# A change to a kernel

A Trainium2 kernel in raw Bass. Each change is traced through the code before it is run; then its result is given, and at the end why.

## The inputs

From the reference program:

~~~python
D_MODEL = 1024
BATCH = 1
SEQ = 256
DEPTH = 2
MIX_WIDTH = D_MODEL
MLA_HEADS = 8
MLA_V = (MIX_WIDTH // 2) // MLA_HEADS
MLA_NOPE = 64
MLA_ROPE = 32
MLA_Q_LORA = D_MODEL // 4
MLA_KV_LORA = D_MODEL // 8
FOX_HEADS = 8
FOX_HEAD_DIM = (MIX_WIDTH // 2) // FOX_HEADS
FOX_W = FOX_HEADS * FOX_HEAD_DIM
IN_SPLITS = (MLA_Q_LORA, MLA_KV_LORA, MLA_ROPE, FOX_W, FOX_W, FOX_W, FOX_HEADS)
IN_COLS = sum(IN_SPLITS)
Q_BLOCK = 128
ROPE_THETA = 10000.0
D_FF = D_MODEL * 7 // 2
N_EXPERTS = 8
TOP_K = 2
EPS = 1e-6
DEPTH_2 = 1
HEAD_DIM = 64
RWKV_HEADS = 8
RWKV_DIM = RWKV_HEADS * HEAD_DIM
LORA_W = 64
LORA_A = 64
LORA_G = 128
RWKV_COLS = 3 * RWKV_DIM + LORA_W + LORA_A + LORA_G
ATTN_PATTERNS = ((128, 1), (512, 4), (2048, 16))
ATTN_HEADS_PER_GROUP = 4
ATTN_HEADS = ATTN_HEADS_PER_GROUP * len(ATTN_PATTERNS)
ATTN_DIM = ATTN_HEADS * HEAD_DIM
ATTN_COLS = 3 * ATTN_DIM
ATTN_OUT_DIM = ATTN_HEADS_PER_GROUP * HEAD_DIM
ROT_DIM = HEAD_DIM // 4
ROPE_THETA_2 = 500000.0
def setup_inputs(seed=0):
    out = dict(first_inputs(seed))
    for name, value in second_inputs(seed + 1).items():
        if name != "x":
            out[name + "_2"] = value
    return out
def setup_inputs(seed=0):
    import zlib
    import numpy as np
    out = dict(_drawn_inputs(seed))
    spreads = {}
    factors = {'q_norm_g': 3.171,
     'norm1_g_2': 2.999,
     'a_gate0_2': 2.722,
     'gn_w_2': 25.458,
     'gn_b_2': 22.396,
     'q_norm_g_2': 6.99,
     'k_norm_g_2': 8.0,
     'b_merge_2': 6.474,
     'b_router_group_2': 33.715,
     'b_router_expert_2': 38.968,
     'norm2_g_2': 7.449}
    for name, (base, spread) in spreads.items():
        noise = np.random.default_rng([zlib.crc32(name.encode()), seed]).standard_normal(out[name].shape)
        drawn = base * np.exp(spread * noise) if base else spread * noise
        out[name] = jnp.asarray(drawn.astype(out[name].dtype))
    for name, factor in factors.items():
        out[name] = (out[name] * factor).astype(out[name].dtype)
    return out
~~~

## The kernel

This version passes the check below. Parts that the changes do not touch are left out, as marked.

~~~python
import itertools
from contextlib import ExitStack, nullcontext
import numpy as np
import concourse.bass as bass
from concourse import mybir
ALU = mybir.AluOpType
ACT = mybir.ActivationFunctionType
F32 = mybir.dt.float32
I32 = mybir.dt.int32
AX = mybir.AxisListType.X
P = 128
D = 1024
# ... lines 13 to 16 left out
RING, LATE, EXTRA = 14, 2, 4
HEADS = 8
HD = 64
# ... lines 20 to 23 left out
def vector_columns():
# ... lines 25 to 31 left out
    at, out = 0, {}
    for name, n in cols:
        out[name] = slice(at, at + n)
        at += n
    return out, at
def table_columns():
    cols = [("ident", 128), ("ones", 128), ("heads2", 128), ("tri", 128), ("rot2", 128),
            ("freq1", 1), ("freq2", 1), ("causal", 128), ("iota", 128), ("eps", 1), ("row", 1)]
    at, out = 0, {}
    for name, n in cols:
        out[name] = slice(at, at + n)
        at += n
    return out, at
STRICT, INCL, UNIT, RESET = slice(768, 832), slice(832, 896), slice(896, 960), slice(960, 1216)
# ... lines 46 to 54 left out
TAB, NTAB = table_columns()
# ... lines 56 to 58 left out
    def up(self, k=1):
        self.count += k
        return self.sem, k
    def at(self, n):
        return self.sem, n + self.base
    def last(self):
        return self.sem, self.base + self.count
# ... lines 66 to 77 left out
        self.ordered, self.skipped = 0, 0
# ... lines 79 to 90 left out
    def load(self, sp, j, turn=0):
        p = self.order[j % self.slots]
        at = turn * self.n + (self.first + j)
# ... lines 94 to 119 left out
        at = self.starts[j % len(self.starts)]
# ... lines 121 to 129 left out
    def load(self, sp, j, turn=0):
# ... lines 131 to 141 left out
        at = (self.turned + turn) * (16 * self.per) + 16 * (j // len(self.arrived) + 1)
        eng.wait_ge(self.arrived[j % len(self.arrived)], at)
        return self.place(j)
    def done(self, j, turn=0):
        return self.used, (self.turned + turn) * self.n + (j + 1)
SHARED = {"turned_ready": "flip_out",
          "logits_done": "chain_done", "logits_out": "mid_out",
          "final_ready": "chain_done", "final_used": "mid_out", "rounds_over": "exp_done",
          "squares_added": "row_done", "o_squared": "rot_done", "fin_arrived": "ada_arrived", "y_final": "xg_ready",
# ... lines 151 to 157 stand in the diff
          "rows_arrived": "x_arrived", "sums_stored": "ada_arrived", "rows_mixed": "kk_step", "rows_turned": "z_done",
          "rows_added": "z_out"}
class Core:
    def __init__(self, nc, ctx, dram):
        self.nc, self.dram = nc, dram
        self.counters, self.family = {}, ""
# ... lines 164 to 211 left out
    def t(self, name):
        return self.tab[:, TAB[name]]
def spread(ap, n):
    return ap.unsqueeze(1).broadcast_to([ap.shape[0], n, ap.shape[1]])
# ... lines 216 to 218 left out
    def link(ins):
        ins.then_inc(*sig.up())
        eng.wait_ge(*sig.last())
# ... lines 222 to 226 left out
def dve_modulation(k, dve, loads, slots, l, c_row, product, link, first=0):
# ... lines 228 to 246 left out
def stage_setup(k, loads, nxt, side):
    nc = k.nc
    small = k.counter("small_arrived")
    act_step = k.counter("act_step")
# ... lines 251 to 253 left out
    with nc.Block() as block:
        @block.sync
        def _(sp):
# ... lines 257 to 267 left out
            side.head(sp)
        @block.scalar
        def _(act):
            act.wait_ge(*small.at(32))
            nc.scalar.activation(c_row, c_row, ACT.Silu).then_inc(*act_step.up())
# ... lines 273 to 284 left out
        def _(dve):
            link = linker(dve, k.counter("dve_step"))
            dve.wait_ge(*act_step.at(1))
# ... lines 288 to 290 left out
            dve_bias(k, 0, slice(0, 2 * ADA_FIRST), link)
            dve_amp(k, 0, 0, link)
    k.close()
class Norms:
    def __init__(self, k, square, groups, bank, lead="ones", count=None):
        self.k, self.square, self.groups, self.bank = k, square, groups, bank
        self.sq_ready, self.sum_ready = k.counter("squares_ready"), k.counter("sums_ready")
        self.var_ready, self.root_ready = k.counter("var_ready"), k.counter("root_ready")
    def act_squares(self, act):
        at = 0
# ... lines 301 to 304 left out
        k, at = self.k, 0
# ... lines 306 to 320 left out
    def act_root(self, act):
        n = len(self.groups)
        act.wait_ge(*self.var_ready.at(n))
        self.k.nc.scalar.activation(self.k.rstd[:, 0:n, :], self.k.rstd[:, 0:n, :], ACT.Sqrt)\
            .then_inc(*self.root_ready.up())
class StreamNorm:
    def __init__(self, k, bank):
        self.k, self.bank = k, bank
        self.square_ready, self.square_used = k.counter("square_ready"), k.counter("square_used")
        self.root_ready, self.scaled = k.counter("root_ready"), k.counter("scaled")
# ... lines 331 to 358 left out
    def act_root(self, act, width=D):
        self.k.nc.scalar.activation(self.k.rstd[:, 0, :], self.bank[:, 0:T], ACT.Sqrt, scale=1.0 / width,
                                    bias=self.k.t("eps")).then_inc(*self.root_ready.up())
    def dve_inverse(self, dve, link):
        dve.wait_ge(*self.root_ready.at(1))
# ... lines 364 to 368 left out
    def act_shift(self, act, dst, shift):
        for t in range(DT):
            act.wait_ge(*self.scaled.at(t + 1))
            self.k.nc.scalar.activation(dst[:, t, :], dst[:, t, :], ACT.Identity, bias=shift[:, t:t + 1])\
                .then_inc(*self.k.counter("h_ready").up())
class TokenNorm(StreamNorm):
    def pe_sums(self, pe):
        rstd, last = self.k.rstd, 1 + (DT - 1) % 2
# ... lines 377 to 386 left out
    def act_token_root(self, inverse):
        self.k.nc.scalar.activation(inverse, self.bank[:, 0:TT], ACT.Sqrt, scale=1.0 / D, bias=self.k.t("eps"))\
            .then_inc(*self.root_ready.up())
# ... lines 390 to 398 left out
def stage_mixer(k, l, loads, nxt, norm, nxt_norm, side=None):
    nc = k.nc
    S = k.counter
    dve_step, act_step = S("dve_step"), S("act_step")
    tile_done, tile_out = S("tile_done"), S("tile_out")
    with ExitStack() as ctx:
# ... lines 405 to 409 left out
        cos, sin = sb("cos", [P, T]), sb("sin", [P, T])
# ... lines 411 to 416 left out
        sq = score[:, 0, 0:3 * T].rearrange("p (t n) -> p t n", t=3)
# ... lines 418 to 431 left out
        with nc.Block() as block:
            @block.sync
            def _(sp):
                sp.dma_start(k.posi[:, :], k.dram["pos1"].partition_broadcast(P)).then_inc(*S("small_arrived").up(16))
                if side is not None:
# ... lines 437 to 439 left out
                    for j in range(side.slots, 2 * side.slots):
                        side.load(sp, j)
# ... lines 442 to 445 left out
                if side is not None:
                    for j in range(2 * side.slots, side.n):
                        side.load(sp, j)
                    for j in range(10, loads.n):
                        sp.wait_ge(*side.done(side.n - side.slots + j - 10))
# ... lines 451 to 461 left out
            def _(pe):
                def product(n):
# ... lines 464 to 483 left out
                    elif kind == "key":
                        mm = nc.tensor.matmul(b[0:64, 0:T], w[:, i * HD:(i + 1) * HD], ckv[:, 0, :], start=True,
# ... lines 486 to 490 left out
                def latent_sums():
                    for g, tiles in enumerate(((0, 1), (2,))):
                        pe.wait_ge(*lat_squares.at(tiles[-1] + 1))
                        for t in tiles:
                            mm = nc.tensor.matmul(lat_sums[:, g * T:(g + 1) * T], k.t("ones"), sq[:, t, :],
# ... lines 496 to 507 left out
            def _(act):
# ... lines 509 to 512 left out
                if side is not None:
                    act.wait_ge(*S("ada_arrived").at(16))
                    a(ada_c, ada_c, ACT.Silu).then_inc(*act_step.up())
                for n, (kind, j, i) in enumerate(items):
# ... lines 517 to 524 left out
                    elif j < 2:
                        if n < 3:
                            a(sq[:, n, :], b[:, 0:T], ACT.Square).then_inc(*lat_squares.up())
                        a((cq[:, 0, :], cq[:, 1, :], ckv[:, 0, :], misc[:, :])[n], b[:, 0:T], ACT.Copy)\
                            .then_inc(*tile_out.up())
                    elif j < 8:
                        dst, h0, scale = (qf, 2, HD ** -0.5) if j < 4 else (kf, 6, 1.0)
# ... lines 532 to 537 left out
                    if n == 1:
                        act.wait_ge(*S("angle_ready").at(1))
                        a(sin[:, :], sin[:, :], ACT.Sin)
# ... lines 541 to 544 left out
                    if n == 7:
                        act.wait_ge(*forget_step.at(1))
                        a(e, e, ACT.Exp, scale=-1.0).then_inc(*act_step.up())
                        act.wait_ge(*act_step.last())
                        a(e, e, ACT.Ln, bias=1.0).then_inc(*forget_step.up())
            @block.vector
            def _(dve):
                v = nc.vector
                link = linker(dve, dve_step)
                def modulation(*js):
                    if side is not None:
                        if js[0] == 0:
                            dve.wait_ge(*act_step.at(1))
                        dve_modulation(k, dve, side, js, l, ada_c, ada_product, link, ADA_FIRST)
                if l:
                    norm.dve_inverse(dve, link)
                norm.dve_scale(k.hT, k.amp[:, l, 0, :], norm.scaled)
                dve.wait_ge(*S("small_arrived").at(16))
                dve_angles(k, link, cos, sin, scratch[:, 0, :], scratch[:, 1, :], k.t("freq1"))
# ... lines 564 to 590 left out
                for i in range(5):
                    if i < 4:
                        dve.wait_ge(*tile_out.at(10 + 2 * i))
                        swapped, x = (qm[rows, 2 * i:2 * i + 2, :] for rows in (slice(96, 128), slice(64, 96)))
                        turned = scratch[64:96, 3:5, :]
                        link(v.tensor_tensor(turned, swapped, spread(sin[96:128, :], 2), ALU.mult))
                        link(v.tensor_tensor(x, x, spread(cos[64:96, :], 2), ALU.mult))
# ... lines 598 to 600 left out
                    else:
                        turned, own = scratch[64:96, 3, :], scratch[64:96, 4, :]
                        link(v.tensor_tensor(turned, misc[96:128, :], sin[96:128, :], ALU.mult))
                        link(v.tensor_tensor(own, misc[64:96, :], cos[64:96, :], ALU.mult))
                        v.tensor_tensor(km[64:96, :, :], spread(own, HEADS), spread(turned, HEADS), ALU.add)
                if side is not None:
                    dve_bias(k, l, slice(2 * ADA_FIRST, 2 * (ADA_FIRST + ADA_LATE)), link)
# ... lines 608 to 611 left out
        sq = score[:, 0, :].rearrange("p (t n) -> p t n", t=DT)
        causal_attention(k, ((qm, km, vm, 96), (qf, kf, vf, 97)), score[:, 1, :], pT, sums, gains, sq, oT)
# ... lines 614 to 617 left out
        with nc.Block() as block:
# ... lines 619 to 622 left out
            def _(pe):
                for n in range(DT):
# ... lines 625 to 632 left out
                    if n == 0:
                        for t in range(DT):
                            mm = nc.tensor.matmul(group_sums[:, t // 4, :], k.t("ones"), sq[:, t, :], start=(t == 0),
# ... lines 636 to 666 left out
def dve_angles(k, link, cos, sin, a, r, freq):
# ... lines 668 to 675 left out
    link(v.tensor_scalar(sin[:, :], a, 3.1415925, -3.1415925, ALU.min, ALU.max))
    link(v.tensor_scalar(r, sin[:, :], -1.0, None, ALU.mult))
    link(v.tensor_tensor(r, r, sin[:, :], ALU.max))
    link(v.tensor_scalar(cos[:, :], r, -1.0, float(np.pi / 2), ALU.mult, ALU.add))
def causal_attention(k, kinds, prob, pT, sums, gains, sq, oT):
    nc = k.nc
    S = k.counter
# ... lines 683 to 685 left out
    prob_ready, turn_done, turn_out = S("prob_ready"), S("turn_done"), S("turn_out")
# ... lines 687 to 692 left out
    with nc.Block() as block:
        @block.tensor
        def _(pe):
# ... lines 696 to 707 left out
            def turn(u):
                _, qb, _ = units[u]
                pe.wait_ge(*prob_ready.at(u + 1))
                if u >= 1:
                    pe.wait_ge(*turn_out.at(u))
# ... lines 713 to 716 left out
                mm.then_inc(*turn_done.up())
            def values(u):
                kind, qb, h0 = units[u]
                v = kinds[kind][2]
                pe.wait_ge(*turn_out.at(u + 1))
                if u >= 2:
                    pe.wait_ge(*o_squared.at(u - 1))
                for i in range(4):
                    half, h = 64 * (i % 2), h0 + i
                    for kb in range(qb + 1):
                        mm = nc.tensor.matmul(k.bank[6 + u % 2][half:half + 64, (i // 2) * P:(i // 2) * P + P],
                                              v[:, kb, h * HD:(h + 1) * HD], turned[u % 2][:, kb, i, :],
# ... lines 729 to 743 left out
        def _(act):
            def exponents(u):
                _, qb, _ = units[u]
                if u >= 2:
                    act.wait_ge(*turn_done.at(u - 1))
# ... lines 749 to 755 left out
            def turned_out(u):
                _, qb, _ = units[u]
                act.wait_ge(*turn_done.at(u + 1))
# ... lines 759 to 763 left out
                last.then_inc(*turn_out.up())
            def squares(u):
# ... lines 766 to 768 left out
                nc.scalar.activation(sq[:, t0:t0 + 2, qb * P:(qb + 1) * P],
# ... lines 770 to 781 left out
        def _(dve):
            v = nc.vector
            link = linker(dve, S("dve_step"))
            def masked(u):
                _, qb, _ = units[u]
                for b in range(2):
                    dve.wait_ge(*scores_done.at(2 * u + b + 1))
                    diagonal = pairs[u % 2][b][:, :, qb * P:(qb + 1) * P]
                    link(v.tensor_tensor(diagonal, diagonal, spread(k.t("causal"), 2), ALU.add))
# ... lines 791 to 818 left out
def stage_dense(k, l, loads, nxt, norm, nxt_norm):
    nc = k.nc
    S = k.counter
# ... lines 822 to 824 left out
    with ExitStack() as ctx:
# ... lines 826 to 835 left out
        side = Loads(side_ring, own + 24, 3)
        with nc.Block() as block:
            @block.sync
            def _(sp):
                sp.dma_start(c_row[:, :], k.dram["c_row"].partition_broadcast(P))\
                    .then_inc(*S("small_arrived").up(16))
                side.head(sp)
# ... lines 843 to 845 left out
                for j in range(loads.slots, loads.n):
                    loads.load(sp, j)
                    done = j - loads.slots + 1
                    for i in range((done - 1) * 25 // 28, done * 25 // 28):
                        side.load(sp, side.slots + i)
# ... lines 851 to 856 left out
            def _(act):
# ... lines 858 to 860 left out
                nc.scalar.activation(c_row[:, :], c_row[:, :], ACT.Silu).then_inc(*S("act_step").up())
# ... lines 862 to 907 left out
            def _(dve):
                link = linker(dve, S("dve_step"))
                norm.dve_inverse(dve, link)
                norm.dve_scale(k.hT, k.amp[:, l, 1, :], norm.scaled)
                for c in range(FFN_CHUNKS):
# ... lines 913 to 919 left out
                    if c == 0:
                        dve.wait_ge(*S("act_step").at(1))
                    for j in range(2 * c, 2 * c + 2):
                        first = ADA_FIRST + ADA_LATE if j < own else -own
                        dve_modulation(k, dve, side, range(j, j + 1), l if j < own else l + 1, c_row[:, :],
                                       product[:, :], link, first)
                dve_bias(k, l, slice(2 * (ADA_FIRST + ADA_LATE), 48), link)
                dve_bias(k, l + 1, slice(0, 48), link)
# ... lines 928 to 937 left out
def stage_route(k, m, norm_gain, shift, norm, loads=None):
    nc = k.nc
    S = k.counter
    E, W, R = m.experts, m.width, m.router_cols
    dve_step, pe_step, act_step = S("dve_step"), S("pe_step"), S("act_step")
# ... lines 943 to 946 left out
    first = slice(0, max(1, P // W))
    def col(name, n=None):
        return small[name][:, :, :] if n is None else small[name][:, :, 0:n]
    with nc.Block() as block:
# ... lines 951 to 956 left out
        def _(act):
# ... lines 958 to 960 left out
            for n in range(4):
                tok, q = n // 2, n % 2
                act.wait_ge(*S("turn_done").at(n + 1))
# ... lines 964 to 970 left out
        def _(pe):
# ... lines 972 to 978 left out
            for n in range(4):
# ... lines 980 to 989 left out
                mm.then_inc(*S("turn_done").up())
# ... lines 991 to 1000 left out
        def _(dve):
# ... lines 1002 to 1004 left out
            norm.dve_scale(k.hT, norm_gain, S("h_ready") if shift is None else norm.scaled)
# ... lines 1006 to 1009 left out
            iota = spread(k.t("iota")[:, 0:E], TT)
# ... lines 1011 to 1017 left out
                link(v.tensor_reduce(col("at"), idx, AX, ALU.min))
                link(v.tensor_tensor(hot, iota[:, :, 0:n], col("at").broadcast_to([P, TT, n]), ALU.is_equal))
                if rest is not None:
                    link(v.scalar_tensor_tensor(rest, hot, 2 * NEG, src, ALU.mult, ALU.add))
            if m.grouped:
# ... lines 1023 to 1025 left out
                link(v.tensor_tensor(gl, logit[:, :, 0:G], spread(bias[:, 0:G], TT), ALU.add))
# ... lines 1027 to 1043 left out
                v.tensor_scalar(col("at"), col("m1"), 0.0, None, ALU.mult).then_inc(*S("logit_step").up())
# ... lines 1045 to 1056 left out
    iota, idx, at = spread(k.t("iota")[:, 0:n], TT), small["idx"][:, :, 0:n], small["at"][:, :, :]
# ... lines 1058 to 1065 left out
class TokenRoute:
    def __init__(self, k, m, norm):
        S = k.counter
# ... lines 1069 to 1114 left out
    def dve(self, dve, link, picks):
# ... lines 1116 to 1118 left out
        dve.wait_ge(*self.norm.root_ready.at(1))
# ... lines 1120 to 1140 left out
        iota = spread(k.t("iota")[:, 0:E], TT)
# ... lines 1142 to 1147 left out
        v.tensor_scalar(col["at"], col["m1"], 0.0, None, ALU.mult).then_inc(*self.logit_step.up())
# ... lines 1149 to 1172 left out
def pick_slots(k, m, experts, link):
    W, n = m.width, experts.stop - experts.start
    for t in range(TT):
        own = m.pick[:, t, experts.start * W:experts.stop * W].rearrange("p (e w) -> p e w", e=n)
        last = k.nc.vector.tensor_tensor(own, spread(k.t("iota")[:, 1:W + 1], n), spread_last(m.place[:, t, experts], W),
# ... lines 1178 to 1182 left out
def pick_rest(k, m, first, link):
    pick_slots(k, m, slice(first, m.experts), link)
    k.nc.vector.memset(m.pick[:, :, m.experts * m.width:m.experts * m.width + P], 0.0)\
        .then_inc(*k.counter("picks_ready").up())
def gate_slots(k, m, dve):
    batches = m.experts * m.width // m.block // 4
    for t in range(TT):
        if t > 0 and m.gated[t] is m.gated[0]:
            dve.wait_ge(*k.counter("turn_done").at(t * batches))
# ... lines 1192 to 1195 left out
def gate_turns(k, m, pe, t, banks):
    B, batches = m.block, m.experts * m.width // m.block // 4
    pe.wait_ge(*k.counter("mask_ready").at(t + 1))
    for b in range(batches):
        n = t * batches + b
        if n >= len(banks):
            pe.wait_ge(*k.counter("turn_out").at(n - len(banks) + 1))
# ... lines 1203 to 1205 left out
        mm.then_inc(*k.counter("turn_done").up())
def gate_out(k, m, act, t, banks):
    B, batches = m.block, m.experts * m.width // m.block // 4
    for b in range(batches):
        n = t * batches + b
        act.wait_ge(*k.counter("turn_done").at(n + 1))
        k.nc.scalar.activation(m.gate_t[0:B, 4 * b:4 * b + 4, t * P:(t + 1) * P],
                               banks[n % len(banks)][0:B, :].rearrange("p (g n) -> p g n", g=4), ACT.Copy)\
            .then_inc(*k.counter("turn_out").up())
# ... lines 1215 to 1234 left out
class BlockWork:
    def __init__(self, k, m, loads, looped):
        S = k.counter
# ... lines 1238 to 1281 left out
    def pe_down(self, pe, g, j):
        w = self.loads.ready(pe, j, g).rearrange("p (f n) -> p f n", f=2)
        for f2 in range(2):
            n = 2 * (j - 32) + f2
            for r in range(self.blocks):
                for q in range(QUADS):
                    mm = self.k.nc.tensor.matmul(self.sum_bank[r][q * TILE:(q + 1) * TILE, :],
                                                 self.m.turned[:, r, n * TILE:(n + 1) * TILE],
                                                 w[:, f2, q * T:(q + 1) * T],
                                                 start=(j == 32 and f2 == 0 and r != 1),
                                                 stop=(j == 45 and f2 == 1), skip_group_check=True)
        mm.then_inc(self.loads.used, 1)
    def pe_expert(self, pe, g, gates, last):
# ... lines 1295 to 1311 left out
        if gates:
            pe.wait_ge(*k.counter("turn_out").at(1))
# ... lines 1314 to 1325 left out
    def act_expert(self, act, g, gates):
        k, m = self.k, self.m
        for c in range(2):
# ... lines 1329 to 1333 left out
            if gates and c == 0:
                act.wait_ge(*k.counter("turn_done").at(1))
                k.nc.scalar.activation(m.gate_t[0:m.width, m.experts - 1, :], self.gate_banks[0][0:m.width, 0:T],
                                       ACT.Copy).then_inc(*k.counter("turn_out").up())
    def dve_last_gate(self, dve, link):
        k, m, e, W = self.k, self.m, self.m.experts - 1, self.m.width
        pick_slots(k, m, slice(e, e + 1), link)
# ... lines 1341 to 1344 left out
    def pe_last_gate(self, pe):
# ... lines 1346 to 1349 left out
        mm.then_inc(*k.counter("turn_done").up())
# ... lines 1351 to 1417 left out
    def dve_turn_rows(self, dve, g):
        m = self.m
        dve.wait_ge(*self.rows_arrived.at(16 * QUADS * g))
        for part in (slice(0, 1), slice(1, self.blocks)):
# ... lines 1422 to 1439 left out
    def dve_expert(self, dve, g, last, between=None):
# ... lines 1441 to 1460 left out
def row_places(k, m, link):
    v, small, W, E = k.nc.vector, m.small, m.width, m.experts
    at, over, n = small["l"][:, :, :], small["l2"][:, :, :], small["idx"][:, :, :]
    link(v.tensor_scalar(over, m.place[:, :, :], W + 0.5, 4096.0, ALU.is_gt, ALU.mult))
    link(v.scalar_tensor_tensor(at, spread(k.t("iota")[:, 0:E], TT), float(W), m.place[:, :, :], ALU.mult, ALU.add))
# ... lines 1466 to 1473 left out
def stage_blocks(k, m, loads, head, again, family, residual_gate, nxt_norm):
    nc = k.nc
    S = k.counter
# ... lines 1477 to 1490 left out
    per_round = {"picked": 2 * (G + 1), "xg_ready": 2 * (G + 1), "silu_done": 6 * G, "hidden_ready": 6 * G,
                 "turned_ready": 6 * G, "y_ready": 2 * G, "spread_done": 4 * G, "acc_done": 4 * G,
                 "picks_ready": 2, "mask_ready": TT, "turn_done": turns, "turn_out": turns}
# ... lines 1494 to 1496 left out
    with nc.Block() as block:
# ... lines 1498 to 1524 left out
        def _(pe):
# ... lines 1526 to 1530 left out
            with pe.If(fullest > W):
# ... lines 1532 to 1539 left out
                for work in rounds():
                    for t in range(TT):
                        gate_turns(k, m, pe, t, work.gate_banks)
                    pe.wait_ge(*k.counter("turn_out").at(turns))
# ... lines 1544 to 1589 left out
        def _(dve):
# ... lines 1591 to 1616 left out
            with dve.If(fullest > W):
# ... lines 1618 to 1626 left out
                for work in rounds():
                    next_round(k, m, more_link)
                    pick_slots(k, m, slice(0, 1), more_link)
# ... lines 1630 to 1658 left out
class LaneWork:
    def __init__(self, k, m, loads, looped):
        S = k.counter
# ... lines 1662 to 1668 left out
        self.mask_ready, self.turn_done, self.turn_out = S("mask_ready"), S("turn_done"), S("turn_out")
# ... lines 1670 to 1674 left out
    def at(self, j, g):
        return (j, g) if self.looped else (g * self.per_group + j, 0)
# ... lines 1677 to 1679 left out
    def dve_pick(self, dve, g):
        k, m, W, L = self.k, self.m, self.m.width, self.lanes
        for t in range(TT):
            k.nc.vector.tensor_tensor(m.pick[:, t, :].rearrange("p (e w) -> p e w", e=L),
                                      spread(k.t("iota")[:, 1:W + 1], L), spread_last(self.own(m.place, t, g), W),
# ... lines 1685 to 1693 left out
    def pe_turns(self, pe, g):
# ... lines 1695 to 1699 left out
        mm.then_inc(*self.turn_done.up())
    def act_turned(self, act, g):
        act.wait_ge(*self.turn_done.at(g + 1))
        self.k.nc.scalar.activation(self.m.gate_t[:, :], self.turn_bank[:, 0:T], ACT.Copy)\
            .then_inc(*self.turn_out.up())
# ... lines 1705 to 1714 left out
    def pe_group(self, pe, g, last=False):
        k, m, loads, W = self.k, self.m, self.loads, self.m.width
        pe.wait_ge(*self.xg_ready.at(g * 2 + 1))
        for j in range(self.up_end):
# ... lines 1719 to 1721 left out
            for i in range(self.depth):
                t = self.depth * (j % self.per_proj) + i
                for e in range(self.lanes):
                    own = slice(e * W, (e + 1) * W)
# ... lines 1726 to 1739 left out
        for j in range(2 * self.per_half):
            w = loads.ready(pe, *self.at(self.up_end + j, g)).rearrange("p (t e f) -> p t e f", t=self.depth, e=self.lanes)
            half = j // self.per_half
            for i in range(self.depth):
                f = self.depth * (j % self.per_half) + i
                for e in range(self.lanes):
                    own = slice(e * W, (e + 1) * W)
# ... lines 1747 to 1752 left out
    def pe_spread(self, pe, g, quarters):
        m = self.m
        for q in quarters:
            if q == 0:
                pe.wait_ge(*self.turn_out.at(g + 1))
# ... lines 1758 to 1770 left out
    def dve_take(self, dve, g, half):
        dve.wait_ge(*self.picked.at(g * 2 + (half + 1)))
        tiles = slice(4 * half, 4 * half + 4)
# ... lines 1774 to 1777 left out
    def dve_group(self, dve, g, last=False):
# ... lines 1779 to 1804 left out
def stage_lanes(k, m, loads, again, family, out, route):
    nc = k.nc
    S = k.counter
# ... lines 1808 to 1818 left out
    per_round = {"picked": 2 * (G + 1), "xg_ready": 2 * (G + 1), "silu_done": G, "hidden_ready": G, "flip_done": G,
                 "flip_out": G, "y_ready": 2 * G, "spread_done": 4 * G, "acc_done": 4 * G, "picks_ready": TT * (G + 1),
                 "mask_ready": TT * G, "turn_done": G, "turn_out": G}
# ... lines 1822 to 1978 left out
def head_slice(half):
    return slice(half * HD, half * HD + HD)
def stage_hybrid(k, loads, nxt, nxt_norm):
    nc = k.nc
    with ExitStack() as ctx:
# ... lines 1984 to 1993 left out
        qk = flat[:, 0:3072].rearrange("p (t n) -> p t n", t=12)
# ... lines 1995 to 1999 left out
        rec = Recurrence(k, mixed, g, tab2, flat, whole, v_back)
        hybrid_front(k, loads, rec, gate, qk, v_tok, dilated, tab2, trig)
        hybrid_attention(k, qk, v_tok, dilated, lent, o, fin)
        rec.scan(loads)
        hybrid_merge(k, loads, nxt, rec, o, fin, gate, acc, nxt_norm)
U_TILES = (12, 13, 4, 5, 6, 7, 0, 1, 2, 3, 8, 9, 10, 11)
# ... lines 2006 to 2011 stand in the diff
    mixed, g, v_back = rec.mixed, rec.g, rec.v_back
    r, kx, v_ = mixed[:, 0:4, :], mixed[:, 4:8, :], mixed[:, 8:12, :]
    at, bt, rt, kt = rec.at, rec.bt, rec.rt, rec.kt
    lw, ag, L = (k.ring[:, 5 + i, :].rearrange("p (n t) -> p n t", n=8) for i in range(3))
    sq = k.ring[:, 5:7, :].rearrange("p s n -> p (s n)")[:, 0:3072].rearrange("p (t n) -> p t n", t=12)
# ... lines 2017 to 2022 left out
    cos, sin = trig[:, 0, :], trig[:, 1, :]
# ... lines 2024 to 2030 left out
    pair_banks = [b[:, :].rearrange("p (t n) -> p t n", t=2) for b in (k.bank[7], k.bank[0], k.bank[5], k.bank[6])]
    c = float(np.exp(-0.5))
    tile_done, tile_out, mixed_ready = S("tile_done"), S("tile_out"), S("mixed_ready")
    lora_done, lora_out, inputs_ready = S("lora_done"), S("lora_out"), S("inputs_ready")
    g_done, g_out = S("g_done"), S("g_out")
    keys_ready, key_squares, key_sums, key_roots = S("keys_ready"), S("key_squares"), S("key_sums"), S("key_roots")
# ... lines 2037 to 2043 stand in the diff
        return slice(4 * d, 4 * d + 4)
    def turned(x, d):
        return x[:, :, ::-1] if d else x
    def pair(j):
        return slice(2 * j, 2 * j + 2)
    with nc.Block() as block:
        @block.sync
        def _(sp):
            sp.dma_start(k.posi[:, :], k.dram["pos2"].partition_broadcast(P)).then_inc(*S("small_arrived").up(16))
            sp.dma_start(lora, k.dram["lora"][:, :]).then_inc(*S("lora_arrived").up(16))
            sp.dma_start(tab2[:, :], k.dram["tab2"][:, :]).then_inc(*S("tab2_arrived").up(16))
# ... lines 2055 to 2060 stand in the diff
            def lora_product(i):
                if i:
                    pe.wait_ge(*lora_out.at(i))
                cols = slice((i // 4) * 512 + (i % 4) * P, (i // 4) * 512 + (i % 4 + 1) * P)
                nc.tensor.matmul(decay_bank[:, 0:T], lora[0:64, cols], mixed[0:64, 12, :], start=True, stop=True)
                nc.tensor.matmul(gate_bank[:, 0:T], lora[64:128, cols], mixed[64:128, 12, :], start=True,
                                 stop=True).then_inc(*lora_done.up())
            def g_products():
                pe.wait_ge(*S("lora_arrived").at(16))
                pe.wait_ge(*inputs_ready.at(2))
                for i in range(4):
                    mm = nc.tensor.matmul(pair_banks[i // 2][:, i % 2, :], lora[:, 1024 + i * P:1024 + (i + 1) * P],
                                          mixed[:, 13, :], start=True, stop=True)
                mm.then_inc(*g_done.up())
            def key_products():
                pe.wait_ge(*key_squares.at(1))
                pe.wait_ge(*g_out.at(1))
                for i in range(2):
                    mm = nc.tensor.matmul(pair_banks[i], k.t("heads2"), tmp[:, pair(i), :], start=True, stop=True)
                mm.then_inc(*key_sums.up())
            def bonus_products():
                pe.wait_ge(*bonus_ready.at(1))
                pe.wait_ge(*lora_out.at(8))
                for i in range(2):
                    mm = nc.tensor.matmul(pair_banks[2 + i], k.t("heads2"), tmp[:, pair(i), :], start=True, stop=True)
                mm.then_inc(*bonus_sums.up())
            def square_products(js):
                for j in js:
                    pe.wait_ge(*squares_ready.at(j // 3 + 1))
# ... lines 2090 to 2101 stand in the diff
                    w = slot_tiles(loads.ready(pe, n // 2))
                b = banks[n % NB]
                if n >= NB:
                    pe.wait_ge(*tile_out.at(n - NB + 1))
                for t in range(DT):
                    if n == 0:
# ... lines 2108 to 2117 left out
                    lora_product(n - 4)
                if n == 10:
                    key_products()
                if n == 24:
                    bonus_products()
                if n == 28:
# ... lines 2124 to 2133 stand in the diff
            act.wait_ge(*S("var_ready").at(1))
            a(inner, inner, ACT.Sqrt).then_inc(*S("outer_ready").up())
            a(outer, first_sum, ACT.Sqrt, scale=1.0 / D, bias=k.t("eps")).then_inc(*S("outer_ready").up())
            act.wait_ge(*S("var_ready").at(2))
            for n in range(48):
                act.wait_ge(*done(n))
# ... lines 2140 to 2146 left out
                elif n < QK_END:
                    a(qk[:, n - NU, :], b, ACT.Copy).then_inc(*tile_out.up())
# ... lines 2149 to 2153 left out
                if n == 1:
                    act.wait_ge(*S("angle_ready").at(1))
                    a(sin, sin, ACT.Sin)
# ... lines 2157 to 2162 left out
                if n == 4:
                    act.wait_ge(*g_done.at(1))
                    a(g[:, 0:2, :], pair_banks[0], ACT.Copy)
                    a(g[:, 2:4, :], pair_banks[1], ACT.Copy).then_inc(*g_out.up())
# ... lines 2167 to 2175 left out
                if n == 13:
                    act.wait_ge(*key_sums.at(1))
                    a(tmp[:, 0:2, :], pair_banks[0], ACT.Sqrt)
                    a(tmp[:, 2:4, :], pair_banks[1], ACT.Sqrt).then_inc(*key_roots.up())
# ... lines 2180 to 2185 left out
                if n == 26:
                    act.wait_ge(*prepared.at(1))
                    act.wait_ge(*tile_out.at(QK_END))
                    for i in range(2):
                        a(sq[:, 6 * i:6 * i + 6, :], qk[:, 6 * i:6 * i + 6, :], ACT.Square)\
                            .then_inc(*squares_ready.up())
                if n in (29, 30, 31):
                    for j in {29: (0, 1), 30: (2, 3), 31: (4, 5)}[n]:
                        act.wait_ge(*sums_ready.at(j + 1))
                        a(sq[:, pair(j), :], pair_banks[j % 4], ACT.Sqrt, scale=1.0 / HD, bias=k.t("eps"))\
                            .then_inc(*root_ready.up())
        @block.vector
        def _(dve):
# ... lines 2199 to 2210 left out
            dve.wait_ge(*S("outer_ready").at(1))
# ... lines 2212 to 2220 left out
            dve_angles(k, link, cos, sin, angle, turns, k.t("freq2"))
# ... lines 2222 to 2224 left out
            dve.wait_ge(*S("outer_ready").at(2))
# ... lines 2226 to 2275 left out
            dve.wait_ge(*bonus_sums.at(1))
            for i in range(2):
                last = v.tensor_tensor(rec.bonus[:, pair(i), :], pair_banks[2 + i], v_[:, pair(i), :], ALU.mult)
            last.then_inc(*bonus_out.up())
            for j in range(6):
                dve.wait_ge(*root_ready.at(j + 1))
                link(v.reciprocal(sq[:, pair(j), :], sq[:, pair(j), :]))
                v.scalar_tensor_tensor(qk[:, pair(j), :], qk[:, pair(j), :], k.v(("qn_g", "kn_g")[j // 3], 0),
                                       sq[:, pair(j), :], ALU.mult, ALU.mult).then_inc(*scaled.up())
# ... lines 2285 to 2295 stand in the diff
    nc = k.nc
    S = k.counter
    units = [(qb, hs) for qb in range(TT) for hs in range(4)]
    N = len(units)
    score = [lent[:, i * 768:(i + 1) * 768] for i in range(3)]
# ... lines 2301 to 2304 left out
    turn_done, turn_out, o_done, o_out = S("turn_done"), S("turn_out"), S("o_done"), S("o_out")
    with nc.Block() as block:
# ... lines 2307 to 2311 left out
        def _(pe):
            def scores(i):
# ... lines 2314 to 2317 left out
                for w in range(3):
                    t = (4 * w + hs) // 2
                    b = k.bank[2 * (i % 2) + w // 2]
                    mm = nc.tensor.matmul(b[:, (w % 2) * T:(w % 2) * T + T], qk[rows, t, qb * P:(qb + 1) * P],
                                          qk[rows, 6 + t, :], start=True, stop=True)
                mm.then_inc(*scores_done.up())
            def turn(i):
                pe.wait_ge(*prob_ready.at(i + 1))
                if i >= 1:
                    pe.wait_ge(*turn_out.at(i))
# ... lines 2328 to 2330 left out
                mm.then_inc(*turn_done.up())
            def values(i):
                _, hs = units[i]
                half = head_slice(hs % 2)
                pe.wait_ge(*turn_out.at(i + 1))
                if i >= 2:
                    pe.wait_ge(*o_out.at(i - 1))
                for j in range(6):
                    w, kb = j // 2, j % 2
                    mm = nc.tensor.matmul(k.bank[6 + i % 2][half, 0:P],
                                          v_tok[:, kb, (4 * w + hs) * HD:(4 * w + hs + 1) * HD], pT[i % 2][:, j, :],
# ... lines 2342 to 2357 left out
        def _(act):
# ... lines 2359 to 2362 left out
            def turned_out(i):
                act.wait_ge(*turn_done.at(i + 1))
# ... lines 2365 to 2370 left out
                last.then_inc(*turn_out.up())
# ... lines 2372 to 2377 left out
        def _(dve):
            v = nc.vector
            link = linker(dve, S("dve_step"))
            def masked(i):
                qb, _ = units[i]
                s, b = score[i % 3], 2 * (i % 2)
                if i >= 3:
                    dve.wait_ge(*turn_done.at(i - 2))
                dve.wait_ge(*scores_done.at(i + 1))
                v.scalar_tensor_tensor(s[:, 0:512], k.bank[b][:, :], HD ** -0.5, dilated[:, qb, 0:512], ALU.mult,
                                       ALU.add)
                v.scalar_tensor_tensor(s[:, 512:768], k.bank[b + 1][:, 0:T], HD ** -0.5, dilated[:, qb, 512:768],
# ... lines 2390 to 2414 left out
def hybrid_merge(k, loads, nxt, rec, o, fin, gate, acc, nxt_norm):
    nc = k.nc
    S = k.counter
    y, bonus, g = rec.y, rec.bonus, rec.g
    sq = k.late[:, LATE, 0:4 * T].rearrange("p (n t) -> p n t", n=4)
    inverse, eps = k.rstd[:, 0, :], rec.tab2[:, 0:1]
    centre, back = fin[:, 0:P], fin[:, P:5 * P].rearrange("p (t m) -> p t m", t=4)
    pair = [slice(0, 2), slice(2, 4)]
# ... lines 2423 to 2426 left out
    tile_done, tile_out, merge_done, merge_out = S("tile_done"), S("tile_out"), S("rot_done"), S("gate_out")
    centre_done, squares_ready, sums_ready = S("z_done"), S("squares_ready"), S("sums_ready")
    root_ready, inverse_ready, back_done, y_ready = S("lat_root"), S("var_ready"), S("turn_done"), S("y_final")
    with nc.Block() as block:
# ... lines 2431 to 2451 left out
        def _(pe):
# ... lines 2453 to 2460 left out
            for i in range(2):
                nc.tensor.matmul(centred[i], centre, y[:, pair[i], :], start=True, stop=True)\
                    .then_inc(*centre_done.up())
            attention_tile(0)
            for i in range(4):
                pe.wait_ge(*squares_ready.at(i // 2 + 1))
                mm = nc.tensor.matmul(head_sums[32 * i:32 * i + 32, :], k.t("heads2")[:, 0:P:4], sq[:, i, :], start=True,
# ... lines 2468 to 2509 left out
        def _(act):
            for i in range(2):
                act.wait_ge(*centre_done.at(i + 1))
                nc.scalar.activation(sq[:, pair[i], :], centred[i], ACT.Square).then_inc(*squares_ready.up())
            act.wait_ge(*S("act_step").at(1))
            act.wait_ge(*sums_ready.at(1))
            nc.scalar.activation(inverse, head_sums, ACT.Sqrt, scale=1.0 / HD, bias=eps).then_inc(*root_ready.up())
# ... lines 2517 to 2520 left out
        def _(dve):
# ... lines 2522 to 2527 left out
            v.memset(eps, 64e-5).then_inc(*S("act_step").up())
            for i in range(2):
                dve.wait_ge(*squares_ready.at(i + 1))
                v.tensor_tensor(y[:, pair[i], :], centred[i], g[:, pair[i], :], ALU.mult)\
                    .then_inc(*S("dve_step").up())
            gate_attention(0)
            dve.wait_ge(*root_ready.at(1))
# ... lines 2535 to 2537 left out
            for i in range(2):
                dve.wait_ge(*back_done.at(i + 1))
                link(v.tensor_tensor(y[:, pair[i], :], y[:, pair[i], :], roots[i], ALU.mult))
                v.tensor_tensor(y[:, pair[i], :], y[:, pair[i], :], bonus[:, pair[i], :], ALU.add)\
# ... lines 2542 to 2560 left out
class Recurrence:
# ... lines 2562 to 2564 left out
        self.at, self.bt, self.rt, self.kt = (k.ring[:, 8 + i, :].rearrange("p (n t) -> p n t", n=8)
                                              for i in range(4))
        self.y, self.bonus, self.v = mixed[:, 0:4, :], mixed[:, 4:8, :], mixed[:, 8:12, :]
        self.decay_end = k.rstd[:, 0, 0:32].rearrange("p (n c) -> p n c", n=8)
    def scan(self, loads):
        k = self.k
        nc = k.nc
        S = k.counter
# ... lines 2573 to 2583 left out
        at, bt, rt, kt = self.at, self.bt, self.rt, self.kt
# ... lines 2585 to 2589 left out
        unit = spread(masks[:, UNIT], 8)
# ... lines 2591 to 2594 left out
        mask_done, mask_out = S("mask_done"), S("mask_out")
# ... lines 2596 to 2600 left out
        def masked(i):
            return spread(masks[:, i * C:(i + 1) * C], 8)
# ... lines 2603 to 2647 left out
        with nc.Block() as block:
            @block.tensor
            def _(pe):
                def fill(p, i):
# ... lines 2652 to 2657 left out
                    pe.wait_ge(*(mask_out.at(MASKS * p + i) if i or not p else y_out.at(2)))
                    left, right = ((kt, at), (kt, rt), (bt, rt))[kind]
                    product(mask_bank, of(cut(left, c)), of(cut(right, c))).then_inc(*mask_done.up())
                def tail_x(c):
                    s = c % 2
                    pe.wait_ge(*(state_out.at(c) if s else row_out.at(x_row(c) - 1)))
                    pe.wait_ge(*mask_out.at(MASKS * (c // 2 + 1)))
# ... lines 2665 to 2769 left out
            def _(dve):
# ... lines 2771 to 2773 left out
                def fill(p, i):
                    kind = i // 2
                    dve.wait_ge(*mask_done.at(MASKS * p + i + 1))
                    v.tensor_tensor((ak, rk, rb)[kind][i % 2], mask_bank,
                                    spread(masks[:, INCL if kind else STRICT], 8), ALU.mult).then_inc(*mask_out.up())
                def tail_state(c):
# ... lines 2780 to 2787 left out
                    first, second = slice(c * C, (c + 1) * C), slice(T - (c + 1) * C, T - c * C)
# ... lines 2789 to 2903 left out
def turned_rows(down):
    wide = down[:QUADS * WIDE].reshape(QUADS, WIDE // TILE, TILE, D)
    narrow = down[QUADS * WIDE:].reshape(QUADS, NARROW // TILE, TILE, D)
    return np.concatenate([part.transpose(1, 0, 2, 3).reshape(-1, D) for part in (wide, narrow)])
def block_pieces(gate, up, down):
# ... lines 2909 to 2911 left out
    for e in range(E):
# ... lines 2913 to 2915 left out
        np.concatenate([p.reshape(-1) for p in pieces], out=out[e])
    return out
def tables():
    t = np.zeros((P, NTAB), np.float32)
    p = np.arange(P)
    t[:, TAB["ident"]] = np.eye(P)
    t[:, TAB["ones"]] = 1
    t[:, TAB["heads2"]] = (p[:, None] // HD == p[None, :] // HD)
    t[:, TAB["tri"]] = (p[:, None] <= p[None, :])
    rot2 = np.zeros((P, P), np.float32)
    for h in (0, HD):
        for i in range(8):
            rot2[h + 8 + i, h + i] = -1
            rot2[h + i, h + 8 + i] = 1
    t[:, TAB["rot2"]] = rot2
    f1 = np.float32(10000.0) ** (-np.arange(16, dtype=np.float32) / np.float32(16))
    t[64:96, TAB["freq1"].start] = np.tile(f1, 2)
    t[96:128, TAB["freq1"].start] = np.concatenate([-f1, f1])
# ... lines 2934 to 2940 stand in the diff
    t[:, TAB["row"]] = p[:, None]
    return t
def recurrence_tables():
    t = np.zeros((P, 1216), np.float32)
    s, u = np.arange(C)[:, None], np.arange(C)[None, :]
    for i in range(6):
# ... lines 2947 to 2955 left out
def finish_tables():
    t = np.zeros((P, 5, P), np.float32)
    same = np.arange(P)[:, None] // HD == np.arange(P)[None, :] // HD
    t[:, 0] = np.eye(P) - same / HD
    for i in range(4):
        t[32 * i, 1 + i, 0:HD] = 1.0
        t[32 * i + 16, 1 + i, HD:P] = 1.0
    return t.reshape(P, 5 * P)
def kernel(**inputs):
# ... lines 2965 to 2988 left out
    def mixer(l):
# ... lines 2990 to 2996 left out
        head = slots_of(np.concatenate([cq, ckv, misc, fq, fk, fv], axis=1))
# ... lines 2998 to 3002 left out
        ukv = x["w_ukv"][l].reshape(P, HEADS, 2, HD).transpose(0, 2, 1, 3).reshape(P, 1024)
        add(np.concatenate([ukv, np.zeros_like(ukv)], axis=1).reshape(1, P, SLOT))
# ... lines 3005 to 3034 left out
def more_arrays(x):
# ... lines 3036 to 3045 left out
    return {"wide": block_pieces(x["moe_w_gate"][0], x["moe_w_up"][0], x["moe_w_down"][0]),
            "lora": lora, "tab2": recurrence_tables(), "fin": finish_tables(), "dilated": np.ascontiguousarray(dilated, np.float32), "router1": router(x["router_w"][0]),
            "router2": router(np.concatenate([x["w_router_group_2"][0], x["w_router_expert_2"][0]], axis=1)),
            "router_b": np.concatenate([x["b_router_group_2"][0], x["b_router_expert_2"][0]])}
~~~

## The check

Each version is built for the chip and then run in the instruction-level simulator with its race detector on. The run must end, and the outputs must be finite and agree with the reference within bounds. A version can fail by a data race, a semaphore race, a deadlock, NaN or inf, wrong values, a read of memory that it has not written, or a refusal by the build. The simulator fills memory that was never written with NaN and refuses most reads of bytes that still belong to an earlier tile.

## Change 1, to the kernel above

~~~diff
--- before.py
+++ after.py
@@ -151,7 +151,7 @@
           "lat_ready": "hidden_ready", "lat_root": "kk_step", "mixed_ready": "hidden_ready", "lora_done": "chain_done", "lora_out": "mid_out", "inputs_ready": "max_ready",
           "g_done": "z_done", "g_out": "z_out", "keys_ready": "kk_step", "key_squares": "state_out",
           "key_sums": "state_done", "key_roots": "inv_out", "prepared": "forget_step", "bonus_ready": "row_out",
-          "bonus_sums": "mask_done", "bonus_out": "mask_out", "rot_out": "turn_out", "outer_ready": "act_step",
+          "bonus_sums": "mask_done", "bonus_out": "mask_out", "key_rot_done": "turn_done", "rot_out": "turn_out", "outer_ready": "act_step",
           "lora_arrived": "ada_arrived", "tab2_arrived": "x_arrived", "router_arrived": "ada_arrived",
           "logits_turned": "rot_done", "inverse_ready": "kk_step", "tok_turned": "z_done", "tok_ready": "z_out",
           "counts_done": "state_done", "totals_done": "y_done", "zeroed": "forget_moved", "rows_placed": "forget_step",
@@ -2006,6 +2006,7 @@
 NU = len(U_TILES)
 QK_END, V_END = NU + 12, NU + 18
 K_READY = 6
+QK_SWAP = 24
 def hybrid_front(k, loads, rec, gate, qk, v_tok, dilated, tab2, trig):
     nc = k.nc
     S = k.counter
@@ -2037,7 +2038,7 @@
     log_ready, exp_done, prepared = S("log_ready"), S("exp_done"), S("prepared")
     bonus_ready, bonus_sums, bonus_out = S("bonus_ready"), S("bonus_sums"), S("bonus_out")
     squares_ready, sums_ready, root_ready = S("squares_ready"), S("sums_ready"), S("root_ready")
-    scaled, rot_done, rot_out = S("scaled"), S("rot_done"), S("rot_out")
+    scaled, rot_done = S("scaled"), (S("rot_done"), S("key_rot_done"))
     def done(n):
         return tile_done.at(n // 2 + 1) if n % 2 == 0 else loads.done(n // 2)
     def both(d):
@@ -2055,6 +2056,15 @@
             sp.dma_start(dilated, k.dram["dilated"][:, :, :]).then_inc(*S("tab2_arrived").up(16))
             for j in range(HYBRID_RING, ATTN_OUT + HYBRID_RING):
                 loads.load(sp, j)
+                if j in (QK_SWAP, QK_SWAP + 1):
+                    i = j - QK_SWAP
+                    sp.wait_ge(*scaled.at(3 * i + 3))
+                    side = slice(6 * i, 6 * i + 6)
+                    for h in (0, HD):
+                        for a, b in ((h, h + 8), (h + 8, h)):
+                            sp.dma_start(sq[a:a + 8, side, :], qk[b:b + 8, side, :]).then_inc(*rot_done[i].up(16))
+            for i in range(2):
+                sp.wait_ge(*rot_done[i].at(64))
             sp.wait_ge(*S("tab2_arrived").at(32))
         @block.tensor
         def _(pe):
@@ -2090,12 +2100,6 @@
                     pe.wait_ge(*(key_roots.at(1) if j < 2 else bonus_out.at(1) if j < 4 else root_ready.at(j - 3)))
                     nc.tensor.matmul(pair_banks[j % 4], k.t("heads2"), sq[:, pair(j), :], start=True, stop=True)\
                         .then_inc(*sums_ready.up())
-            def rot_products(js):
-                for j in js:
-                    pe.wait_ge(*scaled.at(j + 1))
-                    pe.wait_ge(*(root_ready.at(6) if j < 4 else rot_out.at(j - 3)))
-                    nc.tensor.matmul(pair_banks[j % 4], k.t("rot2"), qk[:, pair(j), :], start=True, stop=True)\
-                        .then_inc(*rot_done.up())
             keep_warm(k, k.bank[7], 9)
             for n in range(48):
                 if n % 2 == 0:
@@ -2124,10 +2128,6 @@
                     square_products(range(0, 4))
                 if n == 30:
                     square_products(range(4, 6))
-                if n == 41:
-                    rot_products(range(0, 4))
-                if n == 43:
-                    rot_products(range(4, 6))
         @block.scalar
         def _(act):
             a = nc.scalar.activation
@@ -2285,11 +2285,9 @@
             dve.wait_ge(*scaled.at(6))
             dve.wait_ge(*S("trig_ready").at(1))
             for j in range(6):
-                dve.wait_ge(*rot_done.at(j + 1))
+                dve.wait_ge(*rot_done[j // 3].at(64))
                 link(v.tensor_tensor(qk[:, pair(j), :], qk[:, pair(j), :], spread(cos, 2), ALU.mult))
-                v.tensor_tensor(sq[:, pair(j), :], pair_banks[j % 4], spread(sin, 2), ALU.mult)\
-                    .then_inc(*rot_out.up())
-                dve.wait_ge(*rot_out.last())
+                link(v.tensor_tensor(sq[:, pair(j), :], sq[:, pair(j), :], spread(sin, 2), ALU.mult))
                 link(v.tensor_tensor(qk[:, pair(j), :], qk[:, pair(j), :], sq[:, pair(j), :], ALU.add))
     k.close()
 def hybrid_attention(k, qk, v_tok, dilated, lent, out, fin):
@@ -2934,7 +2932,7 @@
     f2 = np.float32(500000.0) ** (-(np.arange(8, dtype=np.float32) * np.float32(2.0 / 16)))
     t[:, TAB["freq2"].start] = 0
     for h in (0, HD):
-        t[h:h + 16, TAB["freq2"].start] = np.tile(f2, 2)
+        t[h:h + 16, TAB["freq2"].start] = np.concatenate([-f2, f2])
     t[:, TAB["causal"]] = np.where(p[None, :] <= p[:, None], 0, NEG)
     t[:, TAB["iota"]] = p[None, :]
     t[:, TAB["eps"]] = EPS
~~~

### Trace

1. The hunks in order.
   - SHARED gains `"key_rot_done": "turn_done"`.
   - A constant `QK_SWAP = 24` appears.
   - `rot_done` becomes a pair of counters, and the `rot_out` name is dropped.
   - The SP load loop gains eight DMAs from `qk` to `sq` at j = 24 and 25, with waits on `scaled`, then two closing waits at 64.
   - The PE loses `rot_products` and its calls at n = 41 and 43.
   - The DVE waits at 64 and multiplies `sq` in place by sin, where it used to read PSUM `pair_banks`.
   - `freq2` becomes `[-f2, f2]` per head.

2. Arithmetic of the swap. In the old matmul `rot2[h + 8 + i, h + i] = -1` gives out[h+i] = -qk[h+8+i], and `rot2[h + i, h + 8 + i] = 1` gives out[h+8+i] = qk[h+i]. The new pairs for h = 0 are (0, 8) and (8, 0), so sq[0:8] takes qk[8:16] and sq[8:16] takes qk[0:8]. For h = 64 they are (64, 72) and (72, 64). The minus sign is missing from the copy. It is carried by frequency -f2 on rows h..h+7: sin is odd, so those rows get -sin times qk[h+8+i]. Rows h+8..h+15 keep +sin. Both signs agree with the old result.

3. Does cos survive the negative angle? `dve_angles` forms r = max(-sin, sin) on the reduced angle and then cos = pi/2 - r, so cos depends on the magnitude only. The reduction lines are left out. The same function serves `freq1`, whose rows 96:128 hold `np.concatenate([-f1, f1])`, and the printed clamp is symmetric at ±3.1415925. Negative input is therefore within its present use.

4. What of rows 16..63 and 80..127 of `sq`? The old matmul produced zeros there; the new DMAs leave them untouched. They hold what `link(v.reciprocal(sq[:, pair(j), :], ...))` wrote over all 128 partitions. The root includes eps = 1e-6, so the reciprocal is at most about 1000 and finite. The line `t[:, TAB["freq2"].start] = 0` keeps their frequency at zero, so the angle is zero and sin is zero, provided the unseen reduction keeps 0 at 0. The product is 0, as before. No unwritten byte is read, because the reciprocal covered every row of each pair.

5. Order before the DMA. For i = 0, SP waits for `scaled.at(3)`. That count comes from `scalar_tensor_tensor(qk[pair(j)] ...).then_inc(*scaled.up())` for j = 0, 1, 2, which are tiles 0..5. The DMA covers `slice(0, 6)`, the same tiles. Each such instruction is the last reader of sq's reciprocal and the last writer of qk for its pair. Earlier PE reads of sq (`square_products`) precede `sums_ready`, then ACT's Sqrt, then `root_ready`, on which the DVE waits. For i = 1, `scaled.at(6)` covers pairs 3..5, tiles 6..11. The DMA of i = 0 may overlap the DVE's work on pairs 3..5, whose columns are disjoint.

6. Order after the DMA. In the DVE loop, j = 0 waits `rot_done[0].at(64)`, j = 2 the same, and j = 3 and 5 wait `rot_done[1].at(64)`. Each i issues 2 × 2 = 4 DMAs of 16, a sum of 64. Could 64 be met early? Only all four complete totals reach it; no fifth DMA raises that counter in this stage's printed lines. The Trainium skill's page on DMA says that only the full increment means the data has landed, and that partial counts from DMAs sharing a semaphore mislead. Waiting on the full sum respects this. The first DVE write of qk tiles 0..5, the multiply by cos, comes after that wait, so it cannot overwrite a source row still being read. The in-place multiply of sq also follows it.

7. Same-engine hazards on the DVE. The cos multiply, the sin multiply and the add are each wrapped in `link`, which increments and then waits. The add reads qk and sq, both completed by that point. The removed wait `rot_out.last()` is replaced by the second link. Operands start at partition 0, so the different-quadrant warning does not apply. `spread(sin, 2)` is [128, 2, 256], which matches the pair.

8. Can SP's blocking starve the loads? Tiles run n = 0..47 with load n // 2, at most j = 23. SP first blocks on `scaled` after issuing j = 24, so every load the front consumes is already issued. `scaled.at(3)` needs ACT at n = 29 and 30, and `scaled.at(6)` needs n = 31; those use loads up to 15. PE's `square_products(range(4, 6))` at n = 30 waits on root_ready 1 and 2, produced by ACT at n = 29, which depends on tile 29 and its sums from n = 28. No cycle passes through SP. `ATTN_OUT` and `HYBRID_RING` are not printed. If j = 25 lay outside the range the waits at 64 would hang; 48 tiles at two per load put the output weights at 24, and `sq` starting at ring slot 5 leaves room for a ring of several slots, so 25 is expected inside.

9. Does a ring load land on `sq`? It lies in slots 5 and 6. In the old version SP never waited for the end of the DVE's use of sq, and loads ran to ATTN_OUT + HYBRID_RING. The new version issues the same loads later, after more waits. Nothing new can hit those bytes.

10. Removed PE waits. `rot_products` waited for `root_ready.at(6)` to reuse the pair banks, and its own writes to those banks are gone with it. The DVE's reads of its products in those banks are gone too. The last readers are now ACT's Sqrt instructions at n = 29..31. The next printed writers of those banks belong to the following stage's Block. Whether the front's tile banks overlap them is in left-out lines, but no removed wait guarded a remaining access.

11. Semaphores. `rot_done` and `turn_done` were raised by compute elsewhere and now also by DMAs. The same DMA page says to dedicate a semaphore, zero at first DMA use, and to wait for multiples of 16. Here the waits are `n + self.base`, so a base left by other stages only shifts the target. The increments themselves are 16. The Trainium skill does not say that a mixed history is refused, and the distinct stages are separated by Blocks and `k.close()`. Within the front, no printed line uses `turn_done`, `o_squared` or `logits_turned`, so neither alias collides. In attention `S("turn_done")` starts from a base after the 64, assuming the left-out close adds the count.

12. Legality. The DMAs are SBUF to SBUF from SP, eight partitions through dim 0, with free dims 6 × 256 of fp32 and equal shapes. Names `a`, `b`, `side` and `h` are local to the SP function. `QK_SWAP` is defined above the function, and `sq`, `qk` and `scaled` are set before the Block. The remaining text shows no other `rot_out` in the front; left-out lines could hide one, but no printed line does.

13. Forecast. No fault follows from the printed lines. The riskiest new access is the DMA writing `sq` and reading `qk` beside the DVE; `sp.wait_ge(*scaled.at(3 * i + 3))` closes it before and `dve.wait_ge(*rot_done[j // 3].at(64))` after. The residual doubt is the compute semaphores reused for DMA, and the unprinted load range. The version is expected to pass.

Verdict before the run: it passes the check (chance of passing: 82 in 100).

### Result

The version passed the check. It also gave the right result on a Trainium2 chip.

## Why change 1 passed

A near version failed with a semaphore race:

~~~text
SemaphoreRace: SP (I-14997) increments semaphore 176:rot_done from 80 to 96 and is not ordered after DVE (I-15943)'s wait for it >= 80, which can be met by SP (I-14990) (incremented it to 32), SP (I-14991) (incremented it to 48), SP (I-14992) (incremented it to 64), SP (I-14993) (incremented it to 80) and also by SP (I-14991) (incremented it to 48), SP (I-14992) (incremented it to 64), SP (I-14993) (incremented it to 80) and this update: on hardware the wait may pass after either.
~~~

From that version to this one:

~~~diff
--- before.py
+++ after.py
@@ -152,5 +152,5 @@
           "g_done": "z_done", "g_out": "z_out", "keys_ready": "kk_step", "key_squares": "state_out",
           "key_sums": "state_done", "key_roots": "inv_out", "prepared": "forget_step", "bonus_ready": "row_out",
-          "bonus_sums": "mask_done", "bonus_out": "mask_out", "rot_out": "turn_out", "outer_ready": "act_step",
+          "bonus_sums": "mask_done", "bonus_out": "mask_out", "key_rot_done": "turn_done", "rot_out": "turn_out", "outer_ready": "act_step",
           "lora_arrived": "ada_arrived", "tab2_arrived": "x_arrived", "router_arrived": "ada_arrived",
           "logits_turned": "rot_done", "inverse_ready": "kk_step", "tok_turned": "z_done", "tok_ready": "z_out",
@@ -2007,5 +2007,5 @@
 QK_END, V_END = NU + 12, NU + 18
 K_READY = 6
-QK_SWAP = 22
+QK_SWAP = 24
 def hybrid_front(k, loads, rec, gate, qk, v_tok, dilated, tab2, trig):
     nc = k.nc
@@ -2039,5 +2039,5 @@
     bonus_ready, bonus_sums, bonus_out = S("bonus_ready"), S("bonus_sums"), S("bonus_out")
     squares_ready, sums_ready, root_ready = S("squares_ready"), S("sums_ready"), S("root_ready")
-    scaled, rot_done = S("scaled"), S("rot_done")
+    scaled, rot_done = S("scaled"), (S("rot_done"), S("key_rot_done"))
     def done(n):
         return tile_done.at(n // 2 + 1) if n % 2 == 0 else loads.done(n // 2)
@@ -2063,6 +2063,7 @@
                     for h in (0, HD):
                         for a, b in ((h, h + 8), (h + 8, h)):
-                            sp.dma_start(sq[a:a + 8, side, :], qk[b:b + 8, side, :]).then_inc(*rot_done.up(16))
-            sp.wait_ge(*rot_done.at(128))
+                            sp.dma_start(sq[a:a + 8, side, :], qk[b:b + 8, side, :]).then_inc(*rot_done[i].up(16))
+            for i in range(2):
+                sp.wait_ge(*rot_done[i].at(64))
             sp.wait_ge(*S("tab2_arrived").at(32))
         @block.tensor
@@ -2285,5 +2286,5 @@
             dve.wait_ge(*S("trig_ready").at(1))
             for j in range(6):
-                dve.wait_ge(*rot_done.at(64 * (j // 3 + 1)))
+                dve.wait_ge(*rot_done[j // 3].at(64))
                 link(v.tensor_tensor(qk[:, pair(j), :], qk[:, pair(j), :], spread(cos, 2), ALU.mult))
                 link(v.tensor_tensor(sq[:, pair(j), :], sq[:, pair(j), :], spread(sin, 2), ALU.mult))
~~~

The easiest place to break is the DVE's wait before it uses the swapped rows. SP sends eight DMAs in two groups of four, each adding 16. The first group follows `scaled.at(3)` and the second `scaled.at(6)`. Nothing makes the second group follow the first group's increments or the DVE's wait for them, since SP does not wait for the first group before it issues the second and the DVE itself waits for `scaled.at(6)` before its loop, so both groups can be in flight there.

The line that keeps it right is `scaled, rot_done = S("scaled"), (S("rot_done"), S("key_rot_done"))`, with `rot_done[i].up(16)` and `rot_done[j // 3].at(64)`. Each counter gets exactly 4 × 16 = 64, so the wait needs all four DMAs of its own group.

The near version put both groups on one counter and waited at `64 * (j // 3 + 1)`. In its message the first wait reads 80, so the count began at 16. I-14990 to I-14993 take it to 80. I-14997, likely the second group's first DMA, goes from 80 to 96 unordered, and can stand in for one of the four.

The message states the fault: two different sets of increments can each meet the wait, so on hardware it may pass after either. The Trainium skill's DMA page gives the cause: completion is not FIFO, and DMAs in flight on one semaphore can pass a wait early.

The trace in hindsight. The forecast was right. Step 6 decided it: no fifth DMA raises either counter, and the sum of 64 needs all four. Step 8 rested on a guess that j = 25 lies in the load range. Step 11 rested on a left-out close that carries the base, and step 10 on unseen tile banks. The pass settles in the simulator the load range, the reuse of compute counters for DMA and the shared `turn_done`. The reported chip run gave the right result too. Steps 3 and 4 also leaned on the unseen angle reduction, and the right values settle that for these inputs.

To carry over. When a matmul's result is replaced by groups of DMAs that another engine awaits one group at a time, check that each group has its own semaphore, or that the later group is issued only after the wait for the earlier one or after all of the earlier one's increments.
